# A change to a kernel

A Trainium2 kernel in Tile. Each change is traced through the code before it is run; then its result is given, and at the end why.

## The inputs

From the reference program:

~~~python
D_MODEL = 2048
BATCH = 1
SEQ = 128
DEPTH = 1
DEC_BATCH = 1
DEC_SEQ = 512
PAST_LEN = 128
GRID_W = 64
MLA_HEADS = 8
QK_NOPE = 128
QK_ROPE = 64
V_HEAD = 128
Q_LORA = 512
KV_LORA = 256
MLA_WIDTH = MLA_HEADS * V_HEAD
ROPE_AXIS_FREQS = QK_ROPE // 4
ROPE_THETA = 10000.0
Q_BLOCK = 128
RWKV_HEADS = 16
RWKV_HEAD = 64
RWKV_WIDTH = RWKV_HEADS * RWKV_HEAD
DECAY_LORA = 64
ICLR_LORA = 64
GATE_LORA = 128
MIX_WIDTH = MLA_WIDTH + RWKV_WIDTH
OFF_KV = Q_LORA
OFF_KR = OFF_KV + KV_LORA
OFF_RW = OFF_KR + QK_ROPE
RW_COLS = 3 * RWKV_WIDTH + DECAY_LORA + ICLR_LORA + GATE_LORA
IN_COLS = OFF_RW + RW_COLS
D_FF = ((8 * D_MODEL + 3 * 256 - 1) // (3 * 256)) * 256
LN_EPS = 1e-5
RMS_EPS = 1e-6
GN_EPS = 64e-5
ALPHA = (2.0 * DEPTH) ** 0.25
BETA = (8.0 * DEPTH) ** -0.25
kernel_name = "hymba_mla_rwkv7_flow_step"
F32 = jnp.float32
~~~

The reference program's inputs, by name, type and shape:

~~~text
x_prompt: float32 [1, 128, 2048]
x_sample: float32 [1, 512, 2048]
cache_ckv: float32 [1, 1, 128, 256]
cache_krope: float32 [1, 1, 128, 64]
state_wkv_fwd: float32 [1, 1, 16, 64, 64]
state_wkv_bwd: float32 [1, 1, 16, 64, 64]
c: float32 [1, 2048]
c_ctx: float32 [2048]
w_mod: float32 [1, 2048, 12288]
b_mod: float32 [1, 12288]
w_in: float32 [1, 2048, 4160]
q_norm_g: float32 [1, 512]
kv_norm_g: float32 [1, 256]
w_uq: float32 [1, 512, 1536]
w_uk: float32 [1, 256, 1024]
w_uv: float32 [1, 256, 1024]
tok_shift_mu: float32 [1, 3328]
w0_fwd: float32 [1, 1024]
w_up_fwd: float32 [1, 64, 1024]
a0_fwd: float32 [1, 1024]
a_up_fwd: float32 [1, 64, 1024]
w0_bwd: float32 [1, 1024]
w_up_bwd: float32 [1, 64, 1024]
a0_bwd: float32 [1, 1024]
a_up_bwd: float32 [1, 64, 1024]
g_up: float32 [1, 128, 1024]
k_k: float32 [1, 1024]
k_a: float32 [1, 1024]
r_k: float32 [1, 1024]
gn_g: float32 [1, 1024]
gn_b: float32 [1, 1024]
w_out: float32 [1, 2048, 2048]
ln1_g: float32 [1, 2048]
ln1_b: float32 [1, 2048]
w_ffn_gate: float32 [1, 2048, 5632]
w_ffn_up: float32 [1, 2048, 5632]
w_ffn_down: float32 [1, 5632, 2048]
ln2_g: float32 [1, 2048]
ln2_b: float32 [1, 2048]
~~~

## The kernel

This version passes the check below. Parts that the changes do not touch are left out, as marked.

~~~python
import math
from contextlib import ExitStack
import concourse.bass as bass
import concourse.tile as tile
from concourse import mybir
from concourse._compat import with_exitstack
F32 = mybir.dt.float32
F32R = mybir.dt.float32r
AF = mybir.ActivationFunctionType
ALU = mybir.AluOpType
AX = mybir.AxisListType
PSUM = bass.MemoryType.PSUM
P = 128
NS = 512
NP = 128
NT = NS + NP
HN = NT // 2
NK = NT + NP
HK = NK // 2
# ... lines 20 to 23 left out
NPAIR = 8
C = 64
# ... lines 26 to 34 left out
for _n, _w in (("bmod", 192), ("qg", 4), ("kvg", 2), ("mu", 26), ("w0", 16), ("a0", 16), ("kk", 8), ("ka", 8),
# ... lines 36 to 39 left out
CST = {}
_off = 0
for _n, _w in (("ident", 128), ("gmask", 128), ("lmask", 32), ("par", 2), ("blk", 128), ("cen", 128), ("blk2", 2), ("sel", 2),
               ("ones", 1), ("rst", 384), ("rot", 128)):
    CST[_n] = (_off, _w)
# ... lines 45 to 48 left out
N_W = 6
N_RAW = 3
GROUPS = ((0, 2), (2, 2), (4, 4), (8, 4), (12, 4))
N_PART = 3
TURN = 0.5
W_HOP = 2.4
M_HOP = 4.9
FIRST = (8.0, 7.0, 6.0)
RANK_R = 0
RANK_S = 1
RANK_W = 2
RANK_A = 3
RANK_Q = 3
RANK_M = 4
HOPS = ({"load": 3.73, "pow": 3.84, "kk": 1.18, "dec": 1.25, "prep": 1.68, "vr": 2.17, "tv": 0.36, "bk": 0.36, "gram": 1.35,
         "inv": 12.0, "d32": 1.2, "d32b": 1.92, "d64": 1.44, "d64b": 1.44, "x": 0.48, "s": 0.85, "p": 0.72,
         "bon0": 0.92, "bon": 0.36, "cen0": 0.0, "cen": 0.36, "ysq": 0.28, "pow2": 3.84, "gup0": 0.0, "gup": 0.36,
         "wm": 5.98, "ev": 1.0, "sq": 3.77},
# ... lines 67 to 77 stand in the diff
NORM0 = "GV"
NORM1 = "GV"
N_PRE = 6
DONE0 = 0
E_OFF = 1
SP_END = 12
DONE1 = 0
LAST = 6
NORM2 = "GTGV"
NORM3 = "G"
class Tensor:
    def __init__(self, eng):
        self.eng, self.now = eng, 0.0
    def matmul(self, out, lhsT, rhs, start, stop, share=1.0):
        n = 1
        for s in rhs.shape[1:]:
            n *= s
        k, m = lhsT.shape[0], lhsT.shape[-1]
        if rhs.dtype == F32R and n >= 256:
            t = n
        else:
            t = 4 * max(n, 16) * (0.25 if m <= 32 and n > 64 else 0.7 if m <= 32 else 0.8 if m <= 64 else 1.0)
        self.now += share * t / 2400.0
        self.eng.matmul(out, lhsT, rhs, start=start, stop=stop)
    def transpose(self, out, x, ident):
        self.now += 0.11
        self.eng.transpose(out, x, ident)
# ... lines 105 to 107 left out
class Jobs:
    def __init__(self, pe):
        self.pe, self.live = pe, []
    def spawn(self, gen, rank):
        job = Job(gen, rank)
        job.ready = self.pe.now
        self.live.append(job)
        return job
    def step(self):
# ... lines 117 to 121 left out
        job = min((j for j in free if j.ready <= now), key=lambda j: j.rank)
        self.pe.now = now
        try:
            w = next(job.gen)
            job.ready = w if isinstance(w, Job) else self.pe.now + w
        except StopIteration as e:
            job.done, job.result = True, e.value
            self.live.remove(job)
    def run(self, until=None):
        while self.live and not (until and until.done):
            self.step()
@with_exitstack
def step_kernel(ctx: ExitStack, tc: tile.TileContext, a: dict, o: dict, upto: int = 99, npairs: int = NPAIR, dbg=None):
    nc = tc.nc
    HOP = dict(HOPS[0])
    V, A, G, DMA = nc.vector, nc.scalar, nc.gpsimd, nc.sync
    T = Tensor(nc.tensor)
    cp = ctx.enter_context(tc.tile_pool(name="cp", bufs=1))
    sctx = ExitStack()
    sp = sctx.enter_context(tc.tile_pool(name="sp", bufs=1))
    acc_ps = sctx.enter_context(tc.tile_pool(name="accps", bufs=2, space=PSUM))
    m_ps = sctx.enter_context(tc.tile_pool(name="mps", bufs=3, space=PSUM))
    dram = ctx.enter_context(tc.tile_pool(name="dram", bufs=1, space=bass.MemoryType.DRAM))
    uid = [0]
    def nm(s):
        uid[0] += 1
        return f"{s}_{uid[0]}"
    def tile_(name, n, tag, bufs, dtype=F32):
        return sp.tile([P, n], dtype, tag=tag, name=nm(name), bufs=bufs)
    rctx = ExitStack()
    rp = rctx.enter_context(tc.tile_pool(name="rp", bufs=1))
    def rtile(name, n, tag, bufs, dtype=F32):
        return rp.tile([P, n], dtype, tag=tag, name=nm(name), bufs=bufs)
    def slot(name, dtype=F32):
        return rtile(name, NT, "s", N_S, dtype)
    def edge(name):
        return tile_(name, 644, "e", N_E)
# ... lines 159 to 162 left out
    def acc():
        return acc_ps.tile([P, 2, 512], F32, tag="acc", name=nm("acc"))
    def mps():
        return m_ps.tile([P, 512], F32, tag="m", name=nm("m"))
    def xps():
        return m_ps.tile([P, 512], F32, tag="x", name=nm("x"), bufs=1)
    vec = cp.tile([P, NV], F32, name="vec")
    DMA.dma_start(out=vec, in_=a["vecs"])
    cst = sp.tile([P, CST["rot"][0]], F32, name="cst")
    DMA.dma_start(out=cst, in_=a["consts"][:, :CST["rot"][0]])
    def vcol(name, i=0, n=1):
        return vec[:, VEC[name][0] + i: VEC[name][0] + i + n]
    def con(name):
        return cst[:, CST[name][0]: CST[name][0] + CST[name][1]]
    ident = con("ident")
# ... lines 178 to 181 left out
    def ts(eng, out, x, s1, s2=None, op0=ALU.mult, op1=ALU.add):
# ... lines 183 to 186 left out
    def stt(out, x, s, y, op0, op1):
        V.scalar_tensor_tensor(out=out, in0=x, scalar=s, in1=y, op0=op0, op1=op1)
# ... lines 189 to 194 left out
    mu_h = derived("mu_h", vcol("mu", 0, 26), 26, 0.5, 0.0)
    mu_c = derived("mu_c", vcol("mu", 0, 26), 26, -1.0, 1.0)
    w0_h = derived("w0_h", vcol("w0", 0, 16), 16, 0.5, 0.0)
    a0_h = derived("a0_h", vcol("a0", 0, 16), 16, 0.5, 0.0)
    ka_h = derived("ka_h", vcol("ka", 0, 8), 8, 0.5, 0.0)
    ka_c = derived("ka_c", vcol("ka", 0, 8), 8, -0.5, 1.0)
    def load_raw(src):
        raw = tile_("raw", 512, "raw", N_RAW)[:, :src.shape[-1]]
        DMA.dma_start(out=raw, in_=src)
        return raw
    def split_w(r):
        n = r.shape[-1]
        hi = tile_("whi", 512, "whi", N_WS, F32R)[:, :n]
# ... lines 208 to 211 left out
    def split_x(x, mk, n=NT):
        hi, lo = mk("xh", F32R), mk("xl", F32R)
        A.copy(hi[:, :n], x)
        tt(V, lo[:, :n], x, hi[:, :n].bitcast(F32), ALU.subtract)
        return hi, lo
# ... lines 217 to 223 left out
    def granule(ps, w, g, xs):
        for k in range(4):
            kt = g * 4 + k
            yield from mm3(ps, w, k * P, xs[kt], kt == 0, kt == len(xs) - 1)
    class Weights:
        def __init__(self, srcs):
            self.srcs = iter(srcs)
            self.raw, self.ahead = None, None
            self.get()
            self.get()
        def get(self):
            w, self.ahead = self.ahead, None if self.raw is None else split_w(self.raw)
            src = next(self.srcs, None)
            self.raw = None if src is None else load_raw(src)
            return w
    def big(ps, ws, xs):
        for g in range(len(xs) // 4):
            yield from granule(ps, ws.get(), g, xs)
    def tiles(srcs, n, g0=0):
        return (src[g0 + g] for src in srcs for g in range(n))
    def run(gen):
        for _ in gen:
            pass
# ... lines 247 to 251 left out
    rms_s = cp.tile([P, 10], F32, name="rms_s")
    def wmod_first(n, c0, w):
        m = 1024 // w
        held = []
        for k in range(0, KT, m):
            raw = rtile("wm", 2 * NT, "w", N_W)[:, :1024].rearrange("p (k c) -> p k c", k=m)
            DMA.dma_start(out=raw, in_=a["w_mod"][n, k: k + m, :, c0: c0 + w].rearrange("k p c -> p k c"))
            held += [raw[:, j] for j in range(m)]
            if len(held) >= 4:
                yield W_HOP
                yield from held
                held = []
    def wmod_ahead(n):
        for k in range(0, KT, 4):
            raw = hp.tile([P, 2048], F32, tag="wm4", name=nm("wm4"), bufs=1).rearrange("p (k c) -> p k c", k=4)
            DMA.dma_start(out=raw, in_=a["w_mod"][n, k: k + 4].rearrange("k p c -> p k c"))
            yield HOP["wm"]
            for j in range(4):
                yield raw[:, j]
    def wmod_chunk(n, raws, c0=0, w=512):
        ps = xps()
        kt = 0
        for raw in raws:
            if isinstance(raw, float):
                yield raw
                continue
            g = kt % 4
            T.matmul(ps[32 * g: 32 * g + 32, :w], cs[:, 2 * kt: 2 * kt + 32], raw, start=kt < 4, stop=kt >= 12)
            kt += 1
        ev = edge("ev")
        V.tensor_copy(ev[:, :w], ps[:, :w])
        yield HOP["ev"]
        p2 = xps()
        nb = w // P
        for b in range(nb):
            T.matmul(p2[:, 2 * b: 2 * b + 2], ev[:, b * P: b * P + P], con("sel"), start=True, stop=True)
        m0 = 4 * n + c0 // P
        out = mod[:, m0: m0 + nb, :].rearrange("p a b -> p (a b)")
        kind = n // 4
        if kind in (1, 4):
            stt(out, p2[:, :2 * nb], 1.0, vcol("bmod", 2 * m0, 2 * nb), ALU.add, ALU.add)
        else:
            tt(V, out, p2[:, :2 * nb], vcol("bmod", 2 * m0, 2 * nb), ALU.add)
        if kind in (2, 5):
            ts(V, out, out, 1.0 / ALPHA, 0.0)
        yield 0.5
    def mcol(kind, kt, cond):
        return mod[:, kind * 16 + kt, cond: cond + 1]
    def modulate(x, h, mk, ks, kc, kt):
# ... lines 301 to 308 stand in the diff
    G.memset(cs, 0.0)
    ctt = hp.tile([P, KT, 2], F32, name="ctt")
    act(ctt, ct, AF.Tanh, scale=0.5)
# ... lines 312 to 318 stand in the diff
    def long(name):
        return rtile(name, 2 * NT, "w", N_W)
    def token_shift(p0, p1, mi, mk=edge):
        u, t, s = mk("u"), mk("t"), mk("us")
        G.memset(u[:, 0:1], 0.0)
        G.memset(u[:, 513:514], 0.0)
        G.memset(u[:, 642:643], 0.0)
        A.copy(u[:, 1:321], p0)
        A.copy(u[:, 321:513], p1[:, :192])
        A.copy(u[:, 514:642], p1[:, 192:320])
        tt(G, t[:, :641], u[:, 0:641], u[:, 2:643], ALU.add)
        act(s[:, :641], u[:, 1:642], AF.Copy, scale=mu_c[:, mi: mi + 1])
        c = mu_h[:, mi: mi + 1]
        stt(s[:, :641], t[:, :641], c, s[:, :641], ALU.mult, ALU.add)
        return ((slice(0, 256), s[:, :256]), (slice(256, 384), s[:, 513:641]), (slice(384, NT), s[:, 256:NS]))
    h1 = []
    xw, xa, xl = (rp.tile([P, NT], F32R, name=n) for n in ("xw", "xa", "xl"))
    sg_d = dram.tile([P, NT], F32, name="sg_d")
    ps0, ps1 = acc(), acc()
    part = [slot("part") for _ in range(N_PART)]
    jobs = Jobs(T)
    order = ExitStack()
    order.enter_context(tc.manual_schedule(engines={mybir.EngineType.PE}))
    def first_mods():
        for k0, nk in GROUPS:
            n, c0 = divmod(k0 * P, 512)
            for q in (n, 4 + n):
                yield from wmod_chunk(q, wmod_first(q, c0, nk * P), c0, nk * P)
            for kt in range(k0, k0 + nk):
                x, h = slot("x"), edge("h")
                DMA.dma_start(out=x, in_=a["xT"][kt])
                h1.append(modulate(x, h, hslot, 0, 1, kt))
    done = {"pair": 0}
    stats = []
    def shifted(f, p0, p1, mk=edge):
        i, j = divmod(f - 2, 3)
        for cols, t in token_shift(p0, p1, f, mk):
            DMA.dma_start(out=rkv_d[i][j][:, cols], in_=t)
        done["pair"] = (f - 1) // 3
# ... lines 358 to 374 left out
    def first_tiles():
        fs = (0, *range(2, 2 + N_PART), 1)
        ws = Weights(a["w_in"][f, k0 // 4][:, k0 % 4 * P: (k0 % 4 + nk) * P] for k0, nk in GROUPS for f in fs)
        for k0, nk in GROUPS:
            last = k0 + nk == KT
            while len(h1) < k0 + nk:
                yield 1.0
            yield M_HOP
            for f in fs:
                w = ws.get()
                if f < 2:
                    for k in range(nk):
                        kt = k0 + k
                        yield from mm3((ps0, ps1)[f], w, k * P, h1[kt], kt == 0, kt == KT - 1)
                    if last:
                        (low_rank, gate_input)[f]()
                    continue
                t = part[f - 2]
                for hs in (slice(0, HN), slice(HN, NT)):
                    ps = mps()[:, :HN]
                    for k in range(nk):
                        xh, xl_ = h1[k0 + k]
                        for i, (ww, xx) in enumerate(((w[0], xh), (w[0], xl_), (w[1], xh))):
                            T.matmul(ps, ww[:, k * P: k * P + P], xx[:, hs], start=k + i == 0, stop=k == nk - 1 and i == 2)
                    if k0:
                        tt(V, t[:, hs], ps, t[:, hs], ALU.add)
                    else:
                        A.copy(t[:, hs], ps)
                    yield 0.0
                if last:
                    shifted(f, t[:, :HN], t[:, HN:], edge if f % 2 else long)
# ... lines 406 to 413 stand in the diff
            if f < 26:
                shifted(f, ps[:, 0, :HN], ps[:, 1, :HN])
                continue
            t = edge("ain")
            A.copy(sv(t), pv(ps))
# ... lines 419 to 424 stand in the diff
        yield HOP["sq"]
        ss = stat_cols(q, con("ones"), 1)
        s_ = rms_s[:, 0:5] if j < 4 else rms_s[:, 5:10]
        if j in (0, 4):
            V.tensor_copy(s_, ss[:, :5])
        else:
            tt(V, s_, ss[:, :5], s_, ALU.add)
        if j in (3, 5):
            ts(V, s_, s_, 1.0 / (512, 256)[j // 4], RMS_EPS)
            tt(G, s_, s_, mhalf[:, :5], ALU.pow)
    def rows(h):
        return slice(64 * h, 64 * h + 64)
    def ch(t):
        return t.rearrange("p (c t) -> p c t", t=C)
    def cc(e):
        return slice(e * C, e * C + C)
    def hrow(h):
# ... lines 442 to 450 left out
    def inverse(mab, more=0.0):
# ... lines 452 to 458 left out
        tb = rtile("it", 272, "it", 1)
# ... lines 460 to 467 left out
        stt(m3, x3[:, :, 0:16], par[0], m3, ALU.mult, ALU.add)
        t3 = tb[:, :256].rearrange("p (t s) -> p t s", s=16)
        t8, m8 = (q.rearrange("p (r x) -> p r x", r=2)[:, :, :128].rearrange("p r (t s) -> p r t s", s=16) for q in (tb, m))
        for t in range(1, 8):
            pd = rtile("ip", 512, "ip", 1)[:, :2 * t * t].rearrange("p (r j s) -> p r j s", r=2, s=t)
            tt(V, pd, t8[:, :, 0:t, 0:t].rearrange("p r s j -> p r j s"),
               m8[:, :, t, 0:t].unsqueeze(2).broadcast_to([P, 2, t, t]), ALU.mult)
            V.tensor_reduce(out=t8[:, :, t, 0:t], in_=pd, op=ALU.add, axis=AX.X)
        lo8, hi8 = slice(0, 8), slice(8, 16)
        for l, r in ((m3[:, hi8, lo8], t3[:, lo8, lo8]), (t3[:, hi8, hi8], None)):
            pd = rtile("ip", 512, "ip", 1).rearrange("p (t j s) -> p t j s", t=8, s=8)
            r = t3[:, hi8, lo8] if r is None else r
            tt(V, pd, l.unsqueeze(2).broadcast_to([P, 8, 8, 8]),
               r.rearrange("p s j -> p j s").unsqueeze(1).broadcast_to([P, 8, 8, 8]), ALU.mult)
# ... lines 482 to 491 left out
        yield HOP["inv"] + more
# ... lines 493 to 500 left out
        lm = con("lmask").unsqueeze(1).broadcast_to([P, NCH, 32])
        tt(V, h10(pm[:, :HN]), d32(lambda pr, e, b: mab[pr, e, 32 * (b % 2): 32 * (b % 2) + 32], t), lm, ALU.mult)
        yield HOP["d32"]
# ... lines 504 to 508 left out
        yield HOP["d32b"]
        f4 = ch(full)
        pm = half5("pm")
        ps = mps()
# ... lines 513 to 520 left out
        yield HOP["d64"]
# ... lines 522 to 527 left out
        yield HOP["d64b"]
        return full
    SPL = ((0, 384), (384, 256))
    def stat_cols(sq, rhs, n, bank=mps):
        ps = bank()
# ... lines 533 to 535 left out
    def spread(st, n, ps2=None):
        outs = []
        w_ = P // n
        for q, (c0, w) in enumerate(SPL):
            ps = mps() if ps2 is None else ps2[:, q, :]
            for j in range(w // P):
                c = c0 // P + j
                for e in range(n):
                    lhs = st[:, c * n + e: c * n + e + 1].broadcast_to([P, w_])
                    T.matmul(ps[w_ * e: w_ * e + w_, j * P: j * P + P], lhs, ident, start=True, stop=True)
            outs.append(ps)
        return outs
    def rpow(src, n, eps, scale, floor=False):
        st = small("st")
        if floor:
            ts(V, st[:, :n], src, eps, None, ALU.max)
        else:
            ts(V, st[:, :n], src, scale, eps)
        rt = small("rt")
        tt(G, rt[:, :n], st[:, :n], mhalf[:, :n], ALU.pow)
# ... lines 556 to 558 left out
    def turn(v, s, j):
        return v if s == j else v[..., ::-1]
    def rwkv_load(i):
        sh = {"carry": rtile("cy", 2 * C, "cy", 1)}
        raw = load_raw(a["lora"][i])
        lw = sh["lw"] = rtile("lw", 512, "lw", 1, F32R)
        A.copy(lw, raw)
        for r_, c_ in ((slice(64, 128), slice(0, 256)), (slice(0, 64), slice(256, 512))):
            tt(V, lw[r_, c_], raw[r_, c_], lw[r_, c_].bitcast(F32), ALU.subtract)
# ... lines 568 to 572 left out
        act(kk, k, AF.Square, scale=vcol("kk", i))
        yield HOP["load"] + (FIRST[0] if i == 0 else 0.0)
        ss = stat_cols(kk, con("blk2"), 2)
        rn = rpow(ss[:, :10], 10, 1e-24, 0, floor=True)
        yield HOP["pow"]
        for (c0, w), ps in zip(SPL, spread(rn, 2)):
            stt(kk[:, c0: c0 + w], k[:, c0: c0 + w], vcol("kk", i), ps[:, :w], ALU.mult, ALU.mult)
        sh["ks"] = slot("ks")
        yield HOP["kk"]
        return sh
    def rwkv_decays(i, j, sh):
        k, kk, lw, ks = (sh[n] for n in ("k", "kk", "lw", "ks"))
        ld, ta = slot("ld"), slot("ta")
        for g, sg_ in enumerate(SEG):
# ... lines 587 to 589 left out
            both = [(t, lw[:, c0 + d * P: c0 + d * P + P], x, r_, b, mps()) for t, c0, x, r_, b in
                    ((ld, 0, xw, slice(0, 64), w0_h), (ta, 256, xa, slice(64, 128), a0_h))]
            for t, w, x, r_, b, ps in both:
                T.matmul(ps[:, :w_], w, x[:, sg_], start=True, stop=False)
            for t, w, x, r_, b, ps in both:
                T.matmul(ps[:, :w_], w[r_], xl[r_, sg_], start=False, stop=True, share=0.5)
            for t, w, x, r_, b, ps in both:
                act(turn(t[:, sg_], g, j), ps[:, :w_], AF.Tanh, bias=b[:, col: col + 1], scale=0.5)
            yield 2 * HOP["dec"]
        ts(V, ld, ld, -0.5 * EXPH, -0.5 * EXPH)
        for sg_ in SEG:
            V.tensor_tensor_scan(out=ld[:, sg_], data0=con("rst")[:, :sg_.stop - sg_.start], data1=ld[:, sg_], initial=0.0,
                                 op0=ALU.mult, op1=ALU.add)
# ... lines 603 to 608 left out
        for g, sg_ in enumerate(SEG):
            stt(nb[:, sg_], ta[:, sg_], 1.0, turn(kk[:, sg_], g, j), ALU.add, ALU.mult)
        ts(V, ta, ta, ka_h[:, i: i + 1], ka_c[:, i: i + 1])
        for g, sg_ in enumerate(SEG):
            tt(V, ta[:, sg_], ta[:, sg_], turn(k[:, sg_], g, j), ALU.mult)
        for g, sg_ in enumerate(SEG):
            n_ = ks[:, sg_]
            src = turn(ta[:, sg_], g, j)
# ... lines 617 to 641 left out
    def rwkv_turned(i, j, sh, u):
# ... lines 643 to 653 left out
        for e0, n in EG:
            ps = mps()
            for e in range(n):
                T.transpose(ps[:, e * P: e * P + P], nk[:, e0 + e].rearrange("p b t -> p (b t)"), ident)
            A.copy(bk[:, e0: e0 + n].rearrange("p c b t -> p (c b t)"), ps[:, :n * P])
            yield HOP["bk"]
    def rwkv_grams(i, j, sh, u):
        nk, pr, v = u["nk"], u["pr"], sh["v"]
        sv_, zv, u["bk"] = u["sv"], u["zv"], _ = wide("sv"), wide("zv"), wide("bk")
        mab, mrb = u["mab"], u["mrb"] = ch(slot("mab")), ch(slot("mrb"))
        def values(g):
# ... lines 665 to 667 left out
            for c in range(w_ // C):
                for h in range(2):
                    T.matmul(ps[hrow(h), cc(c)], src[rows(h), cc(c)], ident[rows(h), rows(h)], start=True, stop=True)
# ... lines 671 to 673 left out
        for n_, (e0, n) in enumerate(EG):
            es = slice(e0, e0 + n)
            both = [mps(), mps()]
            for e in range(n):
                for h in range(2):
                    for b in range(2):
                        T.matmul(both[b != h][rows(b), e * P: e * P + P], nk[rows(h), e0 + e, b, :],
                                 pr[h][rows(h), e0 + e].rearrange("p b t -> p (b t)"), start=True, stop=True, share=0.33)
            pa, pb = (ps[:, :n * P].rearrange("p (c b t) -> p c b t", b=2, t=C) for ps in both)
            A.copy(mab[:, es], pa[:, :, 0, :])
            for h in range(2):
                q = rows(1 - h)
                tt(V, pr[h][q, es].rearrange("p c b t -> p c (b t)"), pb[q].rearrange("p c b t -> p c (b t)"),
                   con("gmask")[q].unsqueeze(1).broadcast_to([C, n, P]), ALU.mult)
            tt(V, mrb[:, es], pa[:, :, 1, :], con("gmask")[:, C:].unsqueeze(1).broadcast_to([P, n, C]), ALU.mult)
            if n_:
                values(n_ - 1)
            yield 2 * HOP["gram"]
    EG = ((0, 4), (4, 4), (8, 2))
    def rwkv_chain(i, j, sh, u):
# ... lines 694 to 696 left out
        if j == 0:
            sh["fs"] = rtile("fs", 2 * C, "fs", 2)
            sh["y"] = slot("y")
        y, fs = sh["y"], sh["fs"]
        def lanes(e):
            return [q + e for q in first] + ([(4, 0)[j] + e] if e < 2 else [])
        def both(t, h, e):
# ... lines 704 to 706 left out
        def place(l, e):
            if l == 2:
                return sv_[:, lanes(e)[2] + 1] if e == 0 else fs[:, cc(j)]
# ... lines 710 to 731 left out
        for e in range(4):
# ... lines 733 to 741 left out
            for h in range(2):
                rh = rows(h)
                if 0 in ls:
                    tt(G, lane2(sd, h), both(sv_, h, e), dc[rh, first[0] + e: first[1] + e + 1: gap].unsqueeze(2).broadcast_to([C, 2, C]),
                       ALU.mult)
# ... lines 747 to 750 left out
            else:
                yield HOP["x"]
# ... lines 753 to 756 left out
            A.copy(both(zv, 0, e), lane2(psg, 0))
            V.tensor_copy(both(zv, 1, e), lane2(psg, 1))
# ... lines 759 to 761 left out
            yield HOP["s"]
# ... lines 763 to 769 left out
            for h in range(2):
                rh = rows(h)
                for l in ls:
                    dst = place(l, e)
                    dst = dst[rh, h, :] if len(dst.shape) > 2 else dst[rh]
                    stt(dst, pn[rh, cc(l)], dc[rh, qs_[l]: qs_[l] + 1], sd[rh, cc(l)], ALU.mult, ALU.add)
            if e < 3:
                yield HOP["p"]
        outputs(3)
        if j == 1:
            DMA.dma_start(out=o["states"][i], in_=fs)
    HV = [slice(0, HN), slice(HN, NT)]
    def rwkv_bonus(i, sh):
        r, v, ks = (sh[n] for n in ("r", "v", "ks"))
        stt(ks, ks, vcol("rk", i), r, ALU.mult, ALU.mult)
        yield HOP["bon0"]
        for hs in HV:
            ps = mps()
            T.matmul(ps[:, :HN], con("blk"), ks[:, hs], start=True, stop=True)
            tt(V, ks[:, hs], ps[:, :HN], v[:, hs], ALU.mult)
            yield HOP["bon"]
    def rwkv_post(i, sh):
        ks, y = sh["ks"], sh["y"]
        gw = rtile("gw", P, "gw", 1)
        DMA.dma_start(out=gw, in_=a["g_up"][i])
        ysq, sg = slot("ysq"), slot("sg")
        DMA.dma_start(out=sg, in_=sg_d)
        yield HOP["cen0"]
        for hs in HV:
            ps = mps()
            T.matmul(ps[:, :HN], con("cen"), y[:, hs], start=True, stop=True)
            act(ysq[:, hs], ps[:, :HN], AF.Square)
            V.tensor_copy(y[:, hs], ps[:, :HN])
            yield HOP["cen"]
        yield HOP["ysq"]
        ss = stat_cols(ysq, con("blk2"), 2)
        rn = rpow(ss[:, :10], 10, GN_EPS, 1.0 / 64)
        yield HOP["pow2"]
        for (c0, w), ps in zip(SPL, spread(rn, 2)):
            tt(V, y[:, c0: c0 + w], y[:, c0: c0 + w], ps[:, :w], ALU.mult)
        act(y, y, AF.Identity, bias=vcol("gnb", i), scale=vcol("gng", i))
        tt(G, y, y, ks, ALU.add)
        yield HOP["gup0"]
        for hs in HV:
            ps = mps()
            T.matmul(ps[:, :HN], gw, sg[:, hs], start=True, stop=True)
            tt(V, y[:, hs], y[:, hs], ps[:, :HN], ALU.mult)
            yield HOP["gup"]
        for out, src in ((slice(0, 256), slice(0, 256)), (slice(256, NS), slice(384, NT)), (slice(NS, NT), slice(256, 384))):
            DMA.dma_start(out=mix_d[8 + i][:, out], in_=y[:, src])
    def rwkv():
        def start(i):
            while done["pair"] <= i:
                yield 1.0
            sh = yield from rwkv_load(i)
            u = yield from rwkv_decays(i, 0, sh)
            return sh, u
        def beside_first(i, sh, last):
            if last:
                yield from rwkv_post(*last)
            return sh, (yield from rwkv_decays(i, 1, sh))
        def beside_second(i, sh):
            yield from rwkv_bonus(i, sh)
            if i + 1 < npairs:
                return (yield from start(i + 1))
        sh, u = yield from start(0)
        last = None
        for i in range(npairs):
            for j in range(2):
                yield from rwkv_prep(i, j, sh, u)
                yield from rwkv_grams(i, j, sh, u)
                turned = jobs.spawn(rwkv_turned(i, j, sh, u), TURN)
                side = jobs.spawn(beside_second(i, sh) if j else beside_first(i, sh, last), RANK_S)
                u["u"] = yield from inverse(u["mab"], FIRST[2] if i + j == 0 else 0.0)
                yield turned
                yield from rwkv_chain(i, j, sh, u)
                last = (i, sh)
                yield side
                if side.result:
                    sh, u = side.result
        yield from rwkv_post(*last)
    def wmods(first):
# ... lines 852 to 900 stand in the diff
            A.copy(c[:, NT:NK], c[:, NS:NT])
            DMA.dma_start(out=o["ckv"][j], in_=c[:, NT:NK])
            DMA.dma_start(out=c[:, NS:NT], in_=a["ckv_c"][:, j, :])
            hi, lo = kslot("ch", F32R), kslot("cl", F32R)
            A.copy(hi, c)
# ... lines 906 to 916 stand in the diff
            t = aslot("rp")
# ... lines 918 to 928 stand in the diff
        krl = [kslot("krl", F32R) for _ in range(2)]
        A.copy(krh, krs)
        for h in range(2):
# ... lines 932 to 940 stand in the diff
            for k in range(4):
                yield from mm3(ps, w, k * P, qn[k], k == 0, k == 3)
            return ps
        def rope_part():
            ps = yield from uq()
            q = aslot("qr")
            act(sv(q), pv(ps), AF.Copy, scale=SCALE)
            yield HOP["rope"]
            rope(q)
            t = aslot("qt")
            for h in range(2):
                DMA.dma_start(out=t[rows(1 - h)], in_=q[rows(h)])
            hi = aslot("qi", F32R)
            A.copy(hi, t)
            out = [aslot("qx", F32R) for _ in range(2)]
            for h in range(2):
                A.copy(out[h][rows(h)], q[rows(h)])
# ... lines 958 to 960 left out
        def nope_part():
            ps = yield from uq()
            hi, lo = aslot("qh", F32R), aslot("ql", F32R)
            act(sv(hi), pv(ps), AF.Copy, scale=SCALE)
            stt(sv(lo), pv(ps), SCALE, sv(hi).bitcast(F32), ALU.mult, ALU.subtract)
            return hi, lo
        def keys():
            wh, wl = aw.get()
            ps = acc()
# ... lines 970 to 976 left out
            hi, lo = kslot("kh", F32R), kslot("kl", F32R)
# ... lines 978 to 980 left out
        def values_of_pair():
            wh, wl = aw.get()
            vs = [kslot("vS"), kslot("vS")]
            for c0, n in ((0, 4), (4, 2)):
                ps = acc()
                for c in range(n):
                    i = 0
                    for k in range(2):
                        ws_ = slice(256 * k, 256 * k + 256)
                        ks_ = slice((c0 + c) * P, (c0 + c) * P + P)
# ... lines 991 to 994 left out
                for h in range(2):
                    (V.tensor_copy if h else A.copy)(
                        vs[h][:, c0 * P: (c0 + n) * P].rearrange("p (q c d) -> p q c d", q=n // 2, c=2),
# ... lines 998 to 1006 left out
        def prepare(hd):
            if hd % 2 == 0:
                qx = yield from rope_part()
                vs = yield from values_of_pair()
            else:
                qx, vs = (heads[hd - 1][n] for n in ("qx", "vs"))
            q = yield from nope_part()
            k = yield from keys()
            yield HOP["sc"]
            heads[hd] = dict(q=q, qx=qx, k=k, vs=vs, vS=vs[hd % 2], out=aslot("att"))
# ... lines 1017 to 1022 left out
        def scores(hd, qb):
            ps = acc()
# ... lines 1025 to 1027 left out
            p = aslot("P")
# ... lines 1029 to 1031 left out
        def prompt_scores(hd):
            hh = heads[hd]
            ps = mps()
            product(ps[:, :2 * P], hd, slice(NS, NT), slice(NS, NK))
            ps = ps[:, P:]
            p = hh["pp"] = ap_.tile([P, 2 * P], F32, tag="pp", name=nm("pp"), bufs=1)
            rc = softmax(ps[:, :P].unsqueeze(1), p[:, :P].unsqueeze(1))
            ts(G, p[:, :P], p[:, :P], rc, 0.0)
        def prompt_turn(hd):
            p = heads[hd]["pp"]
            ps = mps()
            T.transpose(ps[:, :P], p[:, :P], ident)
            A.copy(p[:, P:2 * P], ps[:, :P])
        def prompt_values(hd):
            hh = heads[hd]
            ps = mps()
            T.matmul(ps[:, :P], hh["vS"][:, NT:NK], hh["pp"][:, P:2 * P], start=True, stop=True)
            A.copy(hh["out"][:, NS:NT], ps[:, :P])
        def turned(p):
            pt = aslot("PT")
            pp = acc()
            for h_, (c0, w) in enumerate(SPL):
                for c in range(w // P):
                    T.transpose(pp[:, h_, c * P: c * P + P], p[:, c0 + c * P: c0 + c * P + P], ident)
            for h_, (c0, w) in enumerate(SPL):
                (V.tensor_copy if h_ else A.copy)(pt[:, c0: c0 + w], pp[:, h_, :w])
            return pt
        def values(hd, qb, pt):
            hh = heads[hd]
            qs = slice(qb * P, qb * P + P)
            if qb == 0:
                hh["po"] = xps()
            for c in range(5):
                T.matmul(hh["po"][:, qs], hh["vS"][:, c * P: c * P + P], pt[:, c * P: c * P + P], start=c == 0, stop=c == 4)
            if qb == 3:
                A.copy(hh["out"][:, :NS], hh["po"])
                DMA.dma_start(out=mix_d[hd], in_=hh["out"])
        yield from prepare(0)
        ps_ = [(yield from scores(0, 0)), (yield from scores(0, 1))]
        for n in range(32):
            hd, qb = divmod(n, 4)
            yield 3.0 if n + 2 >= 32 else HOP["turn"]
            pt = turned(ps_.pop(0))
            yield 0.0
            if qb == 1 and hd < 7:
                yield from prepare(hd + 1)
            if n + 2 < 32:
                ps_.append((yield from scores(*divmod(n + 2, 4))))
            if qb < 3:
                (prompt_scores, prompt_turn, prompt_values)[qb](hd)
# ... lines 1082 to 1088 stand in the diff
    rctx.close()
    if dbg and "mix" in dbg:
        for j in range(16):
            t = edge("dbg")
            DMA.dma_start(out=t[:, :NT], in_=mix_d[j])
            DMA.dma_start(out=dbg["mix"][j], in_=t[:, :NT])
    sctx.close()
    if upto < 4:
        return
    fp = ctx.enter_context(tc.tile_pool(name="fp", bufs=1, reuse_waits="tile"))
    b_ps = ctx.enter_context(tc.tile_pool(name="bps", bufs=8, space=PSUM, reuse_waits="tile"))
    def ftile(name, n, tag, bufs, dtype=F32):
        return fp.tile([P, n], dtype, tag=tag, name=nm(name), bufs=bufs)
    def fslot(name, dtype=F32):
        return ftile(name, NT, "fs", N_F, dtype)
    def tmp(name, dtype=F32):
        return ftile(name, HN, "ev", 8, dtype)
    def bank():
        return b_ps.tile([P, 512], F32, tag="b", name=nm("b"))
    idn = fp.tile([P, P], F32, name="idn")
    DMA.dma_start(out=idn, in_=a["consts"][:, CST["ident"][0]: CST["ident"][0] + P])
# ... lines 1110 to 1146 left out
    class Quads:
        def __init__(self, gen):
            self.gen = gen(self)
            self.buf, self.beside, self.first = [], None, []
            for _ in range(N_Q - 1):
                self.push()
        def push(self):
            u = next(self.gen, None)
            if u is not None:
                self.buf.append(u)
            if self.beside:
                self.beside.step()
        def get(self):
            self.push()
            return self.buf.pop(0)
        def load(self, src):
            w = src.shape[-1]
            raw = ftile("raw", 512, "raw", N_R)[:, :w]
            DMA.dma_start(out=raw, in_=src)
            return raw
# ... lines 1167 to 1171 left out
        def plain(self, srcs):
            raw, self.first = self.first, []
            for src in srcs:
                raw.append(self.load(src))
                if len(raw) > 4:
                    yield self.split(raw.pop(0))
            for r in raw:
                yield self.split(r)
        def units(self, pairs, begun, follow):
            nxt = None
            for n, src in enumerate(pairs):
# ... lines 1183 to 1190 left out
                def ahead(k):
# ... lines 1192 to 1194 left out
                    elif follow:
                        self.first.append(self.load(follow.pop(0)))
# ... lines 1197 to 1199 left out
                for g in gs:
                    s3 = ftile("raw", 512, "raw", N_R)[:, :src.shape[-1]]
# ... lines 1202 to 1211 left out
                for g in gs:
                    yield self.split(q.pop((3, g)))
                ahead(3)
                for g in gs:
                    if n >= begun:
                        yield self.split(q[1, g])
                    tt(G, q[1, g], q[1, g], q.pop((0, g)), ALU.subtract)
                ahead(0)
                for g in gs:
                    yield self.split(q.pop((1, g)))
                ahead(1)
    def product(qs, ops, ng, m):
        npr = len(ops) // ng
        ps = bank()[:, :HN]
        for g in range(ng):
            wh, wl = qs.get()
# ... lines 1228 to 1254 left out
    def plain(qs, ops, ng, halves, out):
        npr = len(ops) // ng
        for m in range(2):
            ps = [bank()[:, :HN] for _ in halves]
            for q in range(2):
                for g in range(ng):
                    wh, wl = qs.get()
                    for k in range(npr):
                        cs_ = slice(k * P, k * P + P)
                        for t, n in zip(ps, halves):
# ... lines 1265 to 1268 left out
            for t, n in zip(ps, halves):
                out(m, n, t, None)
    def gated(kind, f, zz):
        def out(m, n, ps, u):
# ... lines 1273 to 1275 left out
            for o_, w, cnd in ((0, 192, 0), (192, 128, 1)) if n else ((0, HN, 0),):
                z = zz[m][:, n * HN + o_: n * HN + o_ + w]
                stt(z, c[:, o_: o_ + w], mcol(kind, f + m, cnd), z, ALU.mult, ALU.add)
        return out
    class Norm:
        def __init__(self, c0=0, w=NT, p=P, rooms=None):
            self.cols, self.w, self.p, self.c = slice(c0, c0 + w), w, p, None
# ... lines 1283 to 1308 left out
        def stats(self, a1, a2, eps):
            p = self.p
            m1, m2, v, rs = (ftile(n_, 8, "st", 8)[:p, :5] for n_ in ("m1", "m2", "v", "rs"))
# ... lines 1312 to 1317 left out
        def spread(self, sts):
            p = self.p
            self.mean, self.rstd = self.s1, self.s2
            for st, out in zip(sts, (self.mean, self.rstd)):
                for q0, q1 in ((0, 3), (3, 5)) if self.w > HN else ((0, 5),):
                    ps = bank()
                    for q in range(q0, q1):
                        T.matmul(ps[:, (q - q0) * p: (q - q0) * p + p], st[:, q: q + 1].broadcast_to([p, P]), idn[:p, :p],
                                 start=True, stop=True)
                    cols = slice(q0 * p, q1 * p)
                    if out is self.mean:
                        tt(V, out[:, cols], ps[:, :(q1 - q0) * p], self.c[:, cols], ALU.subtract)
                    else:
                        A.copy(out[:, cols], ps[:, :(q1 - q0) * p])
        def done(self, eps):
            self.spread(self.stats(*self.sums(), eps))
        def apply(self, z, how):
# ... lines 1335 to 1339 left out
            for c in range(0, self.w, HN):
                hs = slice(c, c + HN)
# ... lines 1342 to 1374 left out
        DMA.dma_start(out=t, in_=src)
        return t
    hg, hb = ftile("hg", 32, "hg", 1).rearrange("p (f c) -> p f c", c=2), ftile("hb", 32, "hb", 1).rearrange("p (f c) -> p f c", c=2)
    for c in range(2):
        sc, sh = mod[:, 64:80, c], mod[:, 48:64, c]
# ... lines 1380 to 1382 left out
    def hidden(f, n):
        z = z1[f]
        norms[n].apply(z, (NORM0, NORM1)[n][f % len((NORM0, NORM1)[n])])
        hs = (H1, H2)[n]
        DMA.dma_start(out=z_d[0][f][:, hs], in_=z[:, hs])
# ... lines 1388 to 1397 left out
        DMA.dma_start(out=x, in_=mix_d[j][:, (H1, H2)[n]])
# ... lines 1399 to 1401 left out
    loads.enter_context(tc.manual_schedule(engines={mybir.EngineType.SP}))
# ... lines 1403 to 1411 left out
    for n in range(2):
        if n:
            ms[0].clear()
        for f in range(KT):
# ... lines 1416 to 1422 left out
            hs = (H1, H2)[n]
# ... lines 1424 to 1479 left out
        DMA.dma_start(out=h_d[i][0], in_=p1.bitcast(F32))
# ... lines 1481 to 1492 left out
    class Fetch:
# ... lines 1494 to 1509 left out
        def operand(self, i, m):
            q, hs = {1: (0, None), 5: (1, H1), 7: (1, H2), 4: (3, H1), 6: (3, H2), 2: (5, H1), 3: (5, H2)}[m]
# ... lines 1512 to 1557 left out
    def finish(f, n):
        z, hs = z1[f], (H1, H2)[n]
        norms[n].apply(z, (NORM2, NORM3)[n][f % len((NORM2, NORM3)[n])])
        act(z[:, hs], z[:, hs], AF.Identity, bias=vcol("ln2b", f), scale=vcol("ln2g", f))
        DMA.dma_start(out=o["yT"][f][:, hs], in_=z[:, hs])
# ... lines 1563 to 1622 left out
    order = ExitStack()
    order.enter_context(tc.manual_schedule(engines={mybir.EngineType.PE}))
# ... lines 1625 to 1639 left out
def _constants():
# ... lines 1641 to 1661 left out
    rot = np.zeros((P, P))
# ... lines 1663 to 1671 left out
    cos = np.tile(np.cos(ang.astype(np.float64)).T, (4, 1))
    sin = np.tile(np.sin(ang.astype(np.float64)).T, (4, 1))
    return c, np.stack([cos, sin]).astype(np.float32)
def _layout(x):
# ... lines 1676 to 1687 left out
    q, kv, kr, rw = w[:, :512], w[:, 512:768], w[:, 768:832], w[:, 832:]
# ... lines 1689 to 1694 left out
    out["w_in"] = ftiles(np.concatenate(rw_order(rw) + [q, kv, kr, kr], 1))
# ... lines 1696 to 1732 left out
def kernel(**inputs):
# ... lines 1734 to 1748 left out
    st = got["states"].reshape(NPAIR, 2, C, 2, C).transpose(3, 0, 1, 4, 2).reshape(2, 1, 1, 16, C, C)
# ... lines 1750 to 1752 left out
~~~

## The check

Each version is built for the chip and then run in the instruction-level simulator with its race detector on. The run must end, and the outputs must be finite and agree with the reference within bounds. A version can fail by a data race, a semaphore race, a deadlock, NaN or inf, wrong values, a read of memory that it has not written, or a refusal by the build. The simulator fills memory that was never written with NaN and refuses most reads of bytes that still belong to an earlier tile. Tile gives a tile its slot at its first write; tiles of one tag take their slots in the order in which the code first writes them, while other ready work may be reordered; a deadlock over slots is found when the kernel is built.

## Change 1, to the kernel above

~~~diff
--- before.py
+++ after.py
@@ -67,11 +67,10 @@
         {"load": 3.69, "pow": 2.76, "kk": 0.42, "dec": 1.0, "prep": 3.6, "vr": 1.2, "tv": 0.85, "bk": 0.54, "gram": 1.35,
          "inv": 14.0, "d32": 1.51, "d32b": 1.96, "d64": 1.3, "d64b": 1.44, "x": 0.61, "s": 0.85, "p": 0.72,
          "bon0": 0.94, "bon": 0.36, "cen0": 0.0, "cen": 0.51, "ysq": 0.71, "pow2": 3.84, "gup0": 0.0, "gup": 0.36,
-         "rms": 2.33, "krs": 7.15, "rope": 0.6, "sc": 0.0, "turn": 0.0, "val": 0.0})
+         "rms": 2.33, "sprd": 1.0, "krs": 2.0, "rope": 0.6, "sc": 0.0, "turn": 0.0, "val": 0.0})
 N_WS = 2
-ATT_POS = 23
-N_A = 18
-N_K = 12
+N_A1, N_A2 = 11, 11
+N_K1, N_K2 = 8, 6
 N_F = 63
 N_Q = 4
 N_R = 10
@@ -301,8 +300,9 @@
         ts(V, h[:, :NS], x[:, :NS], mcol(kc, kt, 0), mcol(ks, kt, 0))
         ts(V, h[:, NS:NT], x[:, NS:NT], mcol(kc, kt, 1), mcol(ks, kt, 1))
         return split_x(h[:, :NT], mk)
-    hctx = ExitStack()
-    hp = hctx.enter_context(tc.tile_pool(name="hp", bufs=1))
+    hctx, ectx, actx = ExitStack(), ExitStack(), ExitStack()
+    hp = hctx.enter_context(tc.tile_pool(name="hp", bufs=1, side="right"))
+    ep = ectx.enter_context(tc.tile_pool(name="ep", bufs=1))
     ct = hp.tile([P, KT, 2], F32, name="ct")
     DMA.dma_start(out=ct, in_=a["cT"])
     cs = hp.tile([P, 2 * KT + 30], F32, name="cs")
@@ -312,7 +312,7 @@
     ts(V, ctt, ctt, 0.5, 0.5)
     tt(V, cs[:, :2 * KT], ctt.rearrange("p k c -> p (k c)"), ct.rearrange("p k c -> p (k c)"), ALU.mult)
     def hslot(name, dtype=F32):
-        return hp.tile([P, NT], dtype, tag="hs", name=nm(name), bufs=32)
+        return (ep if len(h1) < 8 else hp).tile([P, NT], dtype, tag="hs", name=nm(name), bufs=16)
     rkv_d = [[dram.tile([P, NT], F32, name=f"rkv{i}{j}") for j in range(3)] for i in range(npairs)]
     att_d = [dram.tile([P, NT], F32, name=f"att{j}") for j in range(7)]
     mix_d = [dram.tile([P, NT], F32, name=f"mix{j}") for j in range(16)]
@@ -406,8 +406,11 @@
                     part[f - 2] = t = None
     def main():
         yield from first_tiles()
-        fs = list(range(2 + N_PART, ATT_POS)) + list(range(26, 30)) + list(range(ATT_POS, 26)) + list(range(30, 33))
-        ws = Weights(tiles([a["w_in"][f] for f in fs], 4))
+        fs = [*range(2 + N_PART, 23), *range(26, 33), 23]
+        end = (24, 25)
+        ws = att["w"] = Weights([*tiles([a["w_in"][f] for f in fs], 4), *(a["w_in"][f, g] for g in range(4) for f in end),
+                                 *(x for i in range(4) for x in (a["w_uq"][8 + i], a["w_uv"][i], a["w_uq"][2 * i], a["w_uk"][2 * i],
+                                                                 a["w_uq"][2 * i + 1], a["w_uk"][2 * i + 1]) if upto >= 3)])
         for f in fs:
             ps = acc()
             yield from big(ps, ws, h1)
@@ -419,6 +422,14 @@
             DMA.dma_start(out=att_d[f - 26], in_=t[:, :NT])
             if f < 32:
                 stats.append(jobs.spawn(squares(f - 26, t), RANK_Q))
+        both = [acc() for _ in end]
+        for g in range(4):
+            for ps in both:
+                yield from granule(ps, ws.get(), g, h1)
+            if g == 1 and upto >= 3:
+                attend()
+        for f, ps in zip(end, both):
+            shifted(f, ps[:, 0, :HN], ps[:, 1, :HN])
     def squares(j, t):
         q = edge("q2")
         act(q[:, :NT], t[:, :NT], AF.Square)
@@ -852,49 +863,55 @@
         yield first
         for n in range(8, 24):
             yield from wmod_chunk(n, wmod_ahead(n))
-    mods = jobs.spawn(first_mods(), RANK_W)
-    if upto >= 2:
-        jobs.spawn(rwkv(), RANK_R)
-    mg = jobs.spawn(main(), RANK_M)
-    if upto >= 3:
-        wm = jobs.spawn(wmods(mods), RANK_W)
-    jobs.run(mg)
-    if upto >= 3:
-        for job in (wm, *stats):
-            jobs.run(job)
-    hctx.close()
-    if upto < 3:
-        jobs.run()
-        order.close()
-        if dbg and "rw" in dbg:
-            t = edge("dbg")
-            DMA.dma_start(out=t[:, :NT], in_=mix_d[8])
-            DMA.dma_start(out=dbg["rw"], in_=t[:, :NT])
-        rctx.close()
-        return
-    HOP.update(HOPS[1])
     SCALE = 1.0 / math.sqrt(192.0)
-    actx = ExitStack()
-    ap_ = actx.enter_context(tc.tile_pool(name="ap", bufs=1, reuse_waits="tile"))
+    att = {}
+    def attend():
+        ectx.close()
+        HOP.update(HOPS[1])
+        att["room"] = actx.enter_context(tc.tile_pool(name="ap1", bufs=1, reuse_waits="tile")), N_A1, N_K1
+        jobs.spawn(attention(), RANK_A)
     def aslot(name, dtype=F32):
-        return ap_.tile([P, NT], dtype, tag="as", name=nm(name), bufs=N_A)
+        pool, n, _ = att["room"]
+        return pool.tile([P, NT], dtype, tag="as", name=nm(name), bufs=n)
     def kslot(name, dtype=F32):
-        return ap_.tile([P, NK], dtype, tag="ak", name=nm(name), bufs=N_K)
-    def rms(j0, n, gname, mk):
+        pool, _, n = att["room"]
+        return pool.tile([P, NK], dtype, tag="ak", name=nm(name), bufs=n)
+    def inputs(j0, n, mk):
         raw = []
         for j in range(n):
             t = mk("araw")
             DMA.dma_start(out=t[:, :NT], in_=att_d[j0 + j])
             raw.append(t)
+        return raw
+    def rms(raw, j0, gname):
+        n = len(raw)
+        st = rms_s[:, 0:5] if j0 == 0 else rms_s[:, 5:10]
+        for c0, w in SPL:
+            ps = xps()
+            for c in range(w // P):
+                T.matmul(ps[:, c * P: c * P + P], st[:, c0 // P + c: c0 // P + c + 1].broadcast_to([P, P]), ident, start=True, stop=True)
+            for j in range(n):
+                stt(raw[j][:, c0: c0 + w], raw[j][:, c0: c0 + w], vcol(gname, j), ps[:, :w], ALU.mult, ALU.mult)
+            yield HOP["sprd"]
+    def attention():
+        for job in stats:
+            yield job
+        raw, ckv = inputs(0, 4, aslot), inputs(4, 2, kslot)
+        krs = kslot("krs")
+        DMA.dma_start(out=krs[:, :NS], in_=att_d[6][:, :NS])
+        DMA.dma_start(out=krs[:, NS:NT], in_=a["kr_c"])
+        DMA.dma_start(out=krs[:, NT:NK], in_=att_d[6][:, NS:NT])
         yield HOP["rms"]
-        pss = spread(rms_s[:, 0:5] if j0 == 0 else rms_s[:, 5:10], 1, acc())
-        for j in range(n):
-            for (c0, w), ps in zip(SPL, pss):
-                stt(raw[j][:, c0: c0 + w], raw[j][:, c0: c0 + w], vcol(gname, j), ps[:, :w], ALU.mult, ALU.mult)
-        return raw
-    def attention():
-        qn = [split_x(t, aslot) for t in (yield from rms(0, 4, "qg", aslot))]
-        ckv = yield from rms(4, 2, "kvg", kslot)
+        yield from rms(raw, 0, "qg")
+        qn = []
+        while raw:
+            qn.append(split_x(raw.pop(0), aslot))
+        rot = att["room"][0].tile([P, P], F32, name="rot")
+        DMA.dma_start(out=rot, in_=a["consts"][:, CST["rot"][0]:])
+        cosn, sinn = aslot("cos"), aslot("sin")
+        DMA.dma_start(out=cosn[:, :NS], in_=a["rope"][0])
+        DMA.dma_start(out=sinn[:, :NS], in_=a["rope"][1])
+        yield from rms(ckv, 4, "kvg")
         cks = []
         for j in range(2):
             c = ckv[j]
@@ -906,11 +923,7 @@
             tt(V, lo, c, hi.bitcast(F32), ALU.subtract)
             cks.append((hi, lo))
         del ckv, c
-        cosn, sinn = edge("cos"), edge("sin")
-        DMA.dma_start(out=cosn[:, :NS], in_=a["rope"][0])
-        DMA.dma_start(out=sinn[:, :NS], in_=a["rope"][1])
-        rot = ap_.tile([P, P], F32, name="rot")
-        DMA.dma_start(out=rot, in_=a["consts"][:, CST["rot"][0]:])
+        DMA.dma_start(out=o["krope"], in_=krs[0:64, NT:NK])
         def rope(x):
             ps = mps()
             T.matmul(ps, rot, x[:, :NS], start=True, stop=True)
@@ -918,11 +931,6 @@
             tt(V, t[:, :NS], ps, sinn[:, :NS], ALU.mult)
             tt(G, x[:, :NS], x[:, :NS], cosn[:, :NS], ALU.mult)
             tt(V, x[:, :NS], x[:, :NS], t[:, :NS], ALU.add)
-        krs = kslot("krs")
-        DMA.dma_start(out=krs[:, :NS], in_=att_d[6][:, :NS])
-        DMA.dma_start(out=krs[:, NS:NT], in_=a["kr_c"])
-        DMA.dma_start(out=krs[:, NT:NK], in_=att_d[6][:, NS:NT])
-        DMA.dma_start(out=o["krope"], in_=krs[0:64, NT:NK])
         yield HOP["krs"]
         rope(krs)
         krh = kslot("krh", F32R)
@@ -932,9 +940,9 @@
             G.memset(krl[h][rows(1 - h)].bitcast(F32), 0.0)
             tt(V, krl[h][rows(h)], krs[rows(h)], krh[rows(h)].bitcast(F32), ALU.subtract)
         del krs
-        yield 0.0
-        aw = Weights([x for i in range(4) for x in (a["w_uq"][8 + i], a["w_uv"][i], a["w_uq"][2 * i], a["w_uk"][2 * i],
-                                                    a["w_uq"][2 * i + 1], a["w_uk"][2 * i + 1])])
+        yield mg
+        ap_ = att["room"][0]
+        aw = att["w"]
         def uq():
             ps = acc()
             w = aw.get()
@@ -1082,7 +1090,28 @@
             yield 1.5 if n + 2 >= 32 else HOP["val"]
             values(hd, qb, pt)
             yield 0.0
-    jobs.spawn(attention(), RANK_A)
+    mods = jobs.spawn(first_mods(), RANK_W)
+    if upto >= 2:
+        jobs.spawn(rwkv(), RANK_R)
+    mg = jobs.spawn(main(), RANK_M)
+    if upto >= 3:
+        wm = jobs.spawn(wmods(mods), RANK_W)
+    jobs.run(mg)
+    if upto >= 3:
+        jobs.run(wm)
+    hctx.close()
+    if upto >= 3:
+        att["room"] = actx.enter_context(tc.tile_pool(name="ap2", bufs=1, side="right", reuse_waits="tile")), N_A2, N_K2
+    if upto < 3:
+        ectx.close()
+        jobs.run()
+        order.close()
+        if dbg and "rw" in dbg:
+            t = edge("dbg")
+            DMA.dma_start(out=t[:, :NT], in_=mix_d[8])
+            DMA.dma_start(out=dbg["rw"], in_=t[:, :NT])
+        rctx.close()
+        return
     jobs.run()
     order.close()
     actx.close()
~~~

### Trace

1. Hunks in order.
   - `HOPS[1]` gains `"sprd"` and alters `"krs"`. `ATT_POS` goes. `N_A`/`N_K` 18/12 become 11/11 and 8/6.
   - `hp` moves to `side="right"`, and a new pool `ep` opens on the default side.
   - `hslot` puts tiles into `ep` or `hp`, 16 buffers each.
   - `main` reorders `fs`, makes one `Weights` stream shared with attention, interleaves f=24 and 25 in two `acc` tiles, and calls `attend()` after g=1.
   - `attend` closes `ep` and opens `ap1`. `aslot`/`kslot` follow `att["room"]`.
   - `rms` is split from the loads and uses `xps` (tag x, 1 buffer) in place of `acc`. cos/sin move from `edge` to `aslot`; `krs` and `rot` are loaded earlier.
   - `yield mg`, then `ap_ = att["room"][0]` and `aw = att["w"]`.
   - The job start-up moves to the end, with `ap2` opened after `hctx.close()`.

2. Which h1 tiles lie in `ep`? `h1.append(modulate(...))` evaluates `len(h1)` as kt. For kt=0..7, `xh` and `xl` take 16 tiles of `ep`; for kt=8..15 they take 16 of `hp`. No tag wraps. At the end, `granule(ps, ws.get(), g, h1)` reads kt=0..3 at g=0 and 4..7 at g=1, both for the two `acc` tiles. `attend()` follows the second tile of g=1. Trips g=2,3 read kt=8..15, all in `hp`. `first_tiles` and every `big` precede this. So `ectx.close()` comes after the last reader of its tiles.

3. Weight order. The list gives g=0: 24, 25; g=1: 24, 25; and so on, and the loop takes g outer, `both` inner. `w_in[f, g]` is the same source as `tiles` yields. After them come uq[8+i], uv[i], uq[2i], uk[2i], uq[2i+1], uk[2i+1]; `prepare` takes rope_part, values_of_pair, nope, keys, then nope, keys. These match. Two splits at most are live in each of the whi/wlo tags (`N_WS = 2`), as any `get` leaves one ahead and hands one out. The third raw buffer remains for `rwkv_load`.

4. Does the f order break `done["pair"]`? f=22 gives 7, f=23 gives 22//3=7, f=24 gives 7, f=25 gives 8. Pair 7 needs f=23, 24, 25, and `start(7)` waits for 8. `rkv_d` is therefore fully written before its trace. Closed.

5. PSUM: acc 2×2, m 3, x 1 banks, total 8, unchanged. `both` holds both acc tiles until `shifted`. Would anything else ask for `acc` meanwhile? The printed rwkv code and squares use mps; attention's early part now uses xps and mps, and its first `acc()` is in `uq`, after `yield mg`. Each accumulation has start at kt=0 and stop at 15 in its own banks, so interleaving cannot clear another group's bits; the Trainium skill's PSUM page confines `first_mm` clearing to one bank.

6. Tag x. `wmod_chunk` keeps `ps = xps()` through yields over 16 matmuls, and PE order is manual. If `rms` wrote its `xps` tile in the middle of a chunk, PE would wait for a release that needs later PE matmuls: a deadlock. So does wm end before attention starts?
   - A chunk costs 4×5.98 in hops, 1.0+0.5, and 16×0.21 PE: about 29 us. Sixteen chunks: about 470 us, begun after `first_mods`, slightly before `main` leaves `first_tiles`.
   - `main` before `attend`: 26 tiles plus four granules, that is 27×16 mm3. With three products over 640 columns each mm3 is 0.8 us: 346 us PE. wm adds about 56 us.
   - rwkv (rank 0) takes a share of PE all that time. Even 20 percent puts `attend` at about 500 us; its transposes, 4-pass fp32 matmuls of grams, inverse and chain point to more, near 25 to 30 percent, so 540 to 575 us.
   
   wm has rank 2 and goes ahead of `main` and attention. The estimate leaves tens of microseconds, so the tag is likely free, though this is a reckoned order, not a wait.

7. Does attention resume before the room is changed? `jobs.run(mg)` leaves right after the step in which mg finishes. With wm done, `jobs.run(wm)` makes no step. Then `ap2` is set before `jobs.run()`. `ap_` reads the new pool. The same estimate as step 6 carries this.

8. Slots of `ap1`, tag as, 11: raw 4; split pairs make 6→5, 7→6, 8→7, 9→8 as `raw.pop(0)` gives up each input. cos, sin: 10. `rp` in `rope(krs)`: 11. It fits exactly. Tag ak, 8: ckv 2 + krs = 3; hi/lo twice = 7; `del ckv, c` gives 5; krh, krl, krl = 8. It also fits exactly.

9. Slots of `ap2`: the old code left 18−8=10 as slots for the heads (qn 8 held, cos/sin in edge) and 12−7=5 ak slots. Now 11 and 6 are free. The head loop's needs are unchanged, so they are met.

10. Space per partition. Old: h 81920, then attention 46080+36864+512+1024=84480. New overlap: `ap1` 28160+24576+512=53248 beside `hp` with 40960 + wm4 8192 + small tiles. Later `ap1`+`ap2` = 53248+46592+1024=100864. The peak grows by 12288 bytes over the old h phase. `N_S` and `N_E` are left out, so no total can be formed; this stays a risk. Stack order holds: ep and ap1 each sit on top of rp, while hp and ap2 are alone on the right.

11. Data. `stats` jobs are all spawned (f=26..31) before `attend`, and attention yields each before reading `rms_s`. `att_d[6]` is written at f=32, before f=23. `krs` is loaded in full before `rope`, which alters only `:NS`, and `krope` is sent from NT:NK. cos/sin are loaded before `rope`. In `rms`, `ps[:, :w]` with w=384 or 256 is wholly written, and V has one PSUM input. `"sprd"` exists in `HOPS[1]`, updated before the spawn; `mg` is bound before any step runs.

12. `ap1` reuses `ep` bytes that PE reads up to g=1; those readers are traced earlier, and the waits are Tile's. The DMA loads of raw wait on PE work that depends on nothing in attention, so no cycle forms.

13. Forecast: no certain fault is found. The riskiest access is `rms`'s `xps` against wm's open chunk, closed only by wm's rank and the time estimate of step 6; next is the 12 KiB growth. A pass is the most probable result.

Verdict before the run: it passes the check (chance of passing: 72 in 100).

### Result

The version passed the check. It also gave the right result on a Trainium2 chip.

## Why change 1 passed

A near version deadlocked:

~~~text
DeadlockException: Deadlock detected!
Tile gw_2381_15241 (needed by I-15242, InstDMACopy from kernel.py::805) is waiting for a slot of tag 'gw' of pool 'rp' (bufs=1); all of that tag's slots are held by gw_2023_13184.
Tile whi_2084_13520 (needed by I-13522, InstTensorCopy from kernel.py::208) is waiting for a slot of tag 'whi' of pool 'sp' (bufs=2); all of that tag's slots are held by whi_2030_13203, whi_2073_13425.
Tile kl_2041_13247 (needed by I-13249, InstTensorTensor from kernel.py::180) is waiting for a slot of tag 'ak' of pool 'ap2' (bufs=6); all of that tag's slots are held by kh_2040_13246, krh_1970_12900, krl_1971_12901, krl_1972_12902, vS_1994_12991, vS_1995_12992.
[cut]
~~~

From that version to this one (the hunks that bear on the fault; 4 others are left out):

~~~diff
--- before.py
+++ after.py
@@ -912,16 +924,5 @@
             cks.append((hi, lo))
         del ckv, c
-        krs = kslot("krs")
-        DMA.dma_start(out=krs[:, :NS], in_=att_d[6][:, :NS])
-        DMA.dma_start(out=krs[:, NS:NT], in_=a["kr_c"])
-        DMA.dma_start(out=krs[:, NT:NK], in_=att_d[6][:, NS:NT])
         DMA.dma_start(out=o["krope"], in_=krs[0:64, NT:NK])
-        yield mg
-        ap_ = att["room"][0]
-        cosn, sinn = edge("cos"), edge("sin")
-        DMA.dma_start(out=cosn[:, :NS], in_=a["rope"][0])
-        DMA.dma_start(out=sinn[:, :NS], in_=a["rope"][1])
-        rot = ap_.tile([P, P], F32, name="rot")
-        DMA.dma_start(out=rot, in_=a["consts"][:, CST["rot"][0]:])
         def rope(x):
             ps = mps()
@@ -940,5 +941,6 @@
             tt(V, krl[h][rows(h)], krs[rows(h)], krh[rows(h)].bitcast(F32), ALU.subtract)
         del krs
-        yield 0.0
+        yield mg
+        ap_ = att["room"][0]
         aw = att["w"]
         def uq():
~~~

The tightest place is tag "ak" of the second attention pool, with `N_K2 = 6`. The calls of `kslot` follow `att["room"]`, so the place of `yield mg` decides which pool holds the rope keys.

In the near version `yield mg` stands before `rope(krs)`. Then `krh` and both `krl` take slots of 'ap2' and stay live for the scores. Head 0 adds two `vS` and `kh`, which makes six; `kl` is the seventh. The message prints exactly these six holders and the waiting kl_2041_13247. None can be released before head 0's scores, which need `kl`. The waits on 'whi' and 'gw' likely follow from it through the shared weight stream and the fixed PE order.

Here `yield mg` comes after the `krl` loop. The first pool takes them exactly: four latent splits from `cks`, `krs`, `krh` and two `krl` fill `N_K1` = 8. All six slots of 'ap2' are then left for `vS` and the keys, against 12 − 7 = 5 in the passing kernel. Head 0 needs four. A later head's keys can wait for the previous head's last scores.

Tag "as" also fits: eight `qn` tiles, `cosn`, `sinn` and `rp` make 11. The slot rule comes from the task and the message, the counts from the code.

The trace in hindsight. The forecast was right. Steps 8 and 9 decided it: 8 "ak" slots filled exactly in the first pool, 6 left against the old 5. Step 9 did not count head 0's four tiles, and took the need from the old surplus.



Steps 6 and 7 rested on a time estimate with a guessed rwkv share of PE, and step 10 on the left-out `N_S` and `N_E`. The result settles that the space suffices and that no cycle over tag x arises. It does not print when `wm` ends. The near version's krh_1970_12900 in 'ap2' shows that there the room was switched before `krh` took its slot; that in this version the room was switched before attention resumed is likely.

To carry over. When a generator's tiles come from a pool chosen at the time of the call, count the long-lived tiles on each side of the yield at which the pool changes, and check that the first head's tiles fit beside those that stay.
